# A change to a kernel

A Trainium2 kernel in Tile for eight cores. Each change is traced through the code before it is run; then its result is given, and at the end why.

## The inputs

From the reference program:

~~~python
D_MODEL = 1024
BATCH = 1
SEQ = 2048
DEPTH = 2
CHUNK = 64
HEAD_DIM = 64
RMS_EPS = 1e-6
ATTN_SCALE = HEAD_DIM ** -0.5
A_HEADS = 4
A_V_DIM = 2 * HEAD_DIM
A_QK = A_HEADS * 2 * HEAD_DIM
A_WIDTH = A_HEADS * A_V_DIM
A_Q_BLOCK = 128
B_HEADS = 8
B_KV_HEADS = 2
B_GROUP = B_HEADS // B_KV_HEADS
B_WIDTH = B_HEADS * HEAD_DIM
B_KV = B_KV_HEADS * HEAD_DIM
WINDOW = 128
WINDOW_CHUNKS = WINDOW // CHUNK
T5_BUCKETS = 32
T5_MAX_DIST = 128
C_HEADS = 16
C_WIDTH = C_HEADS * HEAD_DIM
C_LEFT_CHUNKS = 8
C_BAND = (C_LEFT_CHUNKS + 1) * CHUNK
C_REL_CLIP = 128
EVEN_SIZES = (A_QK, A_QK, A_WIDTH, A_WIDTH, B_WIDTH, B_KV, B_KV, B_WIDTH)
EVEN_IN = 2 * A_QK + 2 * A_WIDTH + 2 * B_WIDTH + 2 * B_KV
EVEN_OUT = A_WIDTH + B_WIDTH
ODD_IN = 4 * C_WIDTH
N_EVEN = (DEPTH + 1) // 2
N_ODD = DEPTH // 2
kernel_name = 'chunk_causal_hybrid_diffattn_swa_chunkattn'
_drawn_inputs = setup_float32
def setup_float32(seed: int = 0) -> dict:
    key = jax.random.key(0)
    ks = jax.random.split(key, 12)
    def nrm(k, shape, scale):
        return jax.random.normal(k, shape, jnp.float32) * scale
    return {
        'x': nrm(ks[0], (BATCH, SEQ, D_MODEL), 1.0),
        'norm_g': 1.0 + nrm(ks[1], (DEPTH, D_MODEL), 0.02),
        'final_g': 1.0 + nrm(ks[2], (D_MODEL,), 0.02),
        't5_table': nrm(ks[3], (T5_BUCKETS, A_HEADS + B_HEADS), 0.2),
        'w_in_even': nrm(ks[4], (N_EVEN, D_MODEL, EVEN_IN), D_MODEL ** -0.5),
        'w_out_even': nrm(ks[5], (N_EVEN, EVEN_OUT, D_MODEL), EVEN_OUT ** -0.5),
        'lam_params': nrm(ks[6], (N_EVEN, 4, HEAD_DIM), 0.1),
        'subln_g': 1.0 + nrm(ks[7], (N_EVEN, A_V_DIM), 0.02),
        'sinks': nrm(ks[8], (N_EVEN, B_HEADS), 0.5),
        'w_in_odd': nrm(ks[9], (N_ODD, D_MODEL, ODD_IN), D_MODEL ** -0.5),
        'w_out_odd': nrm(ks[10], (N_ODD, C_WIDTH, D_MODEL), C_WIDTH ** -0.5),
        'c_rel_bias': nrm(ks[11], (N_ODD, C_HEADS, 2 * C_REL_CLIP + 1), 0.2),
    }
def setup_float32(seed=0):
    import zlib
    import numpy as np
    out = dict(_drawn_inputs(seed))
    spreads = {}
    factors = {'norm_g': 4.019, 'final_g': 7.758, 'subln_g': 8.0, 'sinks': 64.0, 'c_rel_bias': 7.612}
    for name, (base, spread) in spreads.items():
        noise = np.random.default_rng([zlib.crc32(name.encode()), seed]).standard_normal(out[name].shape)
        drawn = base * np.exp(spread * noise) if base else spread * noise
        out[name] = jnp.asarray(drawn.astype(out[name].dtype))
    for name, factor in factors.items():
        out[name] = (out[name] * factor).astype(out[name].dtype)
    return out
def setup_inputs():
    return {k: jnp.asarray(v).astype(jnp.bfloat16) for k, v in setup_float32(0).items()}
~~~

## The kernel

This version passes the check below. Parts that the changes do not touch are left out, as marked.

~~~python
import math
from contextlib import ExitStack
import numpy as np
import concourse.bass as bass
from concourse import mybir
from concourse.libnrt import ArmIdentity
from concourse.kernels.custom_comms.operand import get_peer_info
F16, BF, F32 = mybir.dt.float16, mybir.dt.bfloat16, mybir.dt.float32
AF, OP, AX, ET = mybir.ActivationFunctionType, mybir.AluOpType, mybir.AxisListType, mybir.EngineType
G = [list(range(8))]
NEG = -60000.0
EPS = 1e-6
# ... lines 13 to 33 left out
def kernel(tc, ins, outs):
# ... lines 35 to 39 left out
    PSUM = bass.MemoryType.PSUM
    V, S, T, P = nc.vector, nc.scalar, nc.tensor, nc.gpsimd
# ... lines 42 to 63 left out
    c_id = nc.inline_tensor(np.stack([np.eye(128), np.eye(128)[::-1]], 1).astype(f16), name="idn")
# ... lines 65 to 68 left out
    gat = [nc.dram_tensor(f"gat{b}", [8, 128, 1024], BF) for b in range(2)]
    def toep(d, h, w, n):
        full = d[:, :]
        return bass.AP(tensor=full.tensor, offset=0, ap=[[1, 128], [w, h], [1, n]])
    with (
        tc.tile_pool(name="po", bufs=2, space=PSUM) as po,
        tc.tile_pool(name="cst", bufs=1) as cst,
        tc.tile_pool(name="reg", bufs=1) as reg,
        tc.tile_pool(name="wk", bufs=2) as wk,
    ):
        ps = {}
        def psum_narrow():
# ... lines 81 to 83 left out
            ps["one"] = ps["stack"].enter_context(tc.tile_pool(name="pn", bufs=6, space=PSUM, reuse_waits="tile"))
        def psum_wide():
            ps["stack"].close()
            ps["stack"] = ExitStack()
            ps["two"] = ps["stack"].enter_context(tc.tile_pool(name="pw", bufs=2, space=PSUM, reuse_waits="tile"))
            ps["one"] = ps["stack"].enter_context(tc.tile_pool(name="pn", bufs=2, space=PSUM, reuse_waits="tile"))
        def bank(shape, dt=F32):
            return ps["two"].tile(shape, dt, name="bank", tag="bank")
        def one(shape, dt=F32):
            return ps["one"].tile(shape, dt, name="one", tag="one")
        def rev(ap):
            return bass.AP(tensor=ap.tensor, offset=ap.offset + 127, ap=[*ap.ap[:-1], [-1, 128]])
        psum_narrow()
        def small(shape, dt=F32):
            return po.tile(shape, dt, name="sm", tag="o")
        def bc(ap, n=128):
            return ap.broadcast_to([128, n])
        ij = cst.tile([128, 2, 128], F16, name="ij")
        idn, J = ij[:, 0, :], ij[:, 1, :]
        wrm = cst.tile([128, 512], F16, name="wrm")
        P.memset(wrm[:], 0.0)
        mhalf = cst.tile([128, 4], F32, name="mhalf")
        P.memset(mhalf[:], -0.5)
        warm = cst.tile([128, 4], F32, name="warm")
        S.activation(out=warm[:], in_=mhalf[:], func=AF.Exp)
# ... lines 109 to 114 left out
        def check_rows(ls, n, vt, np_, name):
# ... lines 116 to 128 left out
            fl = wk.tile([1, 1], mybir.dt.int32, name=name, tag="ckf")
            V.tensor_copy(out=fl[:], in_=pf[:])
            return fl
        def ok_of(fl):
            return nc.values_load(fl[0:1, 0:1], engines=[ET.PE, ET.Activation, ET.DVE, ET.Pool, ET.SP], min_val=0, max_val=128)
        def shift_of(rm, n, name):
            pc = small([128, 16])
            T.matmul(pc[:, 0:n], lhsT=ones[:], rhs=rm, start=True, stop=True)
            c = cst.tile([128, 1], F32, name=name)
            V.tensor_reduce(out=c[:], in_=pc[:, 0:n], axis=AX.X, op=OP.add)
            V.tensor_scalar(out=c[:], in0=c[:], scalar1=-1.0 / (128 * n), scalar2=None, op0=OP.mult)
            return c
        wo = cst.tile([128, 8, 1024], BF, name="wo")
        xres = cst.tile([128, 2, 1024], BF, name="xres")
# ... lines 143 to 145 left out
        wi = {s: reg.tile([128, 8, 1024], BF, name=f"wi{s}", offset=16384 * o) for s, o in ((1, 0), (2, 1))}
        def rstd_of(ss, n, scale, name):
            t = wk.tile([128, 4], F32, name=name + "t", tag="rst")
            r = wk.tile([128, 4], F32, name=name + "r", tag="rsr", bufs=3)
            P.tensor_scalar(out=t[:, :n], in0=ss, scalar1=scale, scalar2=EPS, op0=OP.mult, op1=OP.add)
            P.tensor_tensor(out=r[:, :n], in0=t[:, :n], in1=mhalf[:, :n], op=OP.pow)
            return r
        with tc.tile_pool(name="l0", bufs=1) as l0:
# ... lines 154 to 156 left out
            xh = reg.tile([128, 1024], BF, name="xh", offset=73728)
            xns = [reg.tile([128, 1024], F16, name=f"xn{i}", offset=75776 + 2048 * i) for i in range(4)]
            wB = l0.tile([128, 8, 1280], BF, name="wB")
            hTB = l0.tile([128, 8, 384], F16, name="hTB")
# ... lines 161 to 201 left out
            nc.scalar.dma_start(out=t5h[:], in_=ins["t5_table"][:, bass.ds(hd, 1)])
            nc.scalar.dma_start(out=ohAt[:], in_=c_ohA[bass.ds(par, 1), :, :].rearrange("o a b -> (o a) b"))
# ... lines 204 to 210 left out
            nc.sync.dma_start(out=xres[:], in_=ins["x"][0, bass.ds(pid * 256, 256), :].rearrange("(t p) d -> p t d", p=128))
            nc.sync.dma_start(out=xh[:], in_=ins["x"][0, bass.ds(((pid + 7) % 8) * 256 + 128, 128), :])
            nc.sync.dma_start(out=mkAt[:], in_=c_mkA[bass.ds(par, 1), :, :].rearrange("o a b -> (o a) b"))
# ... lines 214 to 216 left out
            nc.sync.dma_start(out=kB[64:66, :, :], in_=c_mkB[bass.ds(pid, 1)].rearrange("o r k n -> (o r) k n"))
            for i in range(0, 2080, 512):
                n = min(512, 2080 - i)
                nc.sync.dma_start(out=zv[:, i:i + n], in_=wrm[:, 0:n])
            nc.sync.dma_start(out=wB[:], in_=w0[:, 2048:3328].rearrange("(t p) c -> p t c", p=128))
            P.memset(vA[:, :, :, 128:130], 1.0)
            P.memset(kB[0:64, :, 320:384], 0.0)
            P.memset(vB[:, :, :, 64:65], 2.0)
# ... lines 225 to 231 stand in the diff
            g0 = l0.tile([128, 8], F32, name="g0")
            V.tensor_copy(out=g0[:], in_=pgm[:])
            psA = small([1, 512])
            T.matmul(psA[:], lhsT=t5h[:], rhs=ohAt[:], start=True, stop=True)
            farA = l0.tile([1, 1], F32, name="farA")
            V.tensor_copy(out=farA[:], in_=psA[:, 0:1])
            V.tensor_scalar(out=vtA[:], in0=psA[:], scalar1=farA[:], scalar2=None, op0=OP.subtract)
            nc.sync.dma_start(out=dA[:, :], in_=vtA[:])
            psB = small([8, 320])
# ... lines 241 to 251 left out
            V.tensor_tensor(out=BA[:], in0=BAr[:], in1=mkAt[:], op=OP.add)
            nc.sync.dma_start(out=BB[:, :, 0:192], in_=toep(dB, 8, 320, 192))
            P.memset(BB[:, :, 192:256], NEG)
            P.memset(BB[64:128, :, 128:192], NEG)
            P.memset(BB[0:64, :, 0:64], NEG)
            xcnt = [0]
            def norm_tiles(srcs, dve=()):
                xl = []
                n = len(srcs)
                ss = wk.tile([128, 4], F32, name="ss", bufs=3)
                for i in range(n):
                    if i in dve:
                        V.tensor_tensor_reduce(out=xns[(xcnt[0] + i) % 4][:], in0=srcs[i], in1=srcs[i], scale=1.0, scalar=0.0, op0=OP.mult, op1=OP.add, accum_out=ss[:, i:i + 1])
                    else:
                        S.activation(out=xns[(xcnt[0] + i) % 4][:], in_=srcs[i], func=AF.Square, accum_out=ss[:, i:i + 1])
                rs = rstd_of(ss[:, 0:n], n, 1.0 / 1024, "rx")
                for i in range(n):
                    t = xns[xcnt[0] % 4]
                    xcnt[0] += 1
                    V.tensor_scalar(out=t[:], in0=srcs[i], scalar1=rs[:, i:i + 1], scalar2=None, op0=OP.mult)
                    xl.append(t)
                return xl
            def transp(xl, dst, lo):
                n = len(xl) * 128
                per = 4 if n <= 256 else 2
                for dp in range(8 // per):
                    pt = one([128, per, n], F16)
                    for k in range(per):
                        for t, xn in enumerate(xl):
                            d = dp * per + k
                            T.transpose(pt[:, k, t * 128:(t + 1) * 128], xn[:, d * 128:(d + 1) * 128], idn)
                    for k in range(per):
                        d = dp * per + k
                        if dp % 2:
                            S.activation(out=dst(d), in_=pt[:, k, lo:n], func=AF.Copy, scale=g0[:, d:d + 1])
                        else:
                            V.tensor_scalar(out=dst(d), in0=pt[:, k, lo:n], scalar1=g0[:, d:d + 1], scalar2=None, op0=OP.mult)
            def projA(c):
# ... lines 290 to 297 left out
                S.copy(out=kA[:, bass.ds(par, 1), 2 * c:2 * c + 2, :].rearrange("p o j k -> p (o j k)"), in_=pk[:])
                V.tensor_copy(out=vA[:, bass.ds(par, 1), 2 * c:2 * c + 2, 0:128].rearrange("p o j k -> p (o j) k"), in_=pv[:])
                if c < 2:
                    V.tensor_copy(out=kS[:, cs], in_=pk[:])
            xp = norm_tiles([xa[:, i, :] for i in (0, 1)], (1,))
            for c in range(4):
                transp(xp, lambda d: hT[:, d, c * 256:(c + 1) * 256], 0)
                if c < 3:
                    xp = norm_tiles([xa[:, 2 * c + 2 + i, :] for i in range(2)])
                projA(c)
            with tc.collective(replica_groups=G, shared_outs=[kA[:], vA[:]], sems=1, stream="kv") as cc:
                for arm in tc.SwitchCoreId([ET.Pool], n=128):
                    r = arm.logical % 8
                    pr = r % 2
                    cc.remote_dma(kA[:, pr], kA[:, pr], remote_sem=cc.sems[0], **route(arm, r, r ^ 1, False))
                    cc.remote_dma(vA[:, pr], vA[:, pr], remote_sem=cc.sems[0], **route(arm, r, r ^ 1, True))
                cc.wait_inc(cc.sems[0], 16, acquire=[kA[:], vA[:]])
            sub = l0.tile([128, 128], F32, name="sub")
            V.tensor_scalar(out=sub[:], in0=sgl[:], scalar1=0.4, scalar2=None, op0=OP.mult)
            lpp = l0.tile([128, 2, 64], F32, name="lpp")
            V.tensor_tensor(out=lpp[:], in0=lpt[:, :, 0, :], in1=lpt[:, :, 1, :], op=OP.mult)
            lps = l0.tile([128, 2], F32, name="lps")
            V.tensor_reduce(out=lps[:], in_=lpp[:], axis=AX.X, op=OP.add)
            lpe = l0.tile([128, 2], F32, name="lpe")
# ... lines 322 to 327 stand in the diff
                for d in range(8):
                    T.matmul(pq[:], lhsT=wA[:, d, 0, :], rhs=hT[:, d, cs], start=(d == 0), stop=(d == 7))
                V.tensor_scalar(out=qA[:, cs], in0=pq[:], scalar1=0.125, scalar2=None, op0=OP.mult)
            def a_gate(c):
                pg = one([128, 4, 128])
                for t in range(4):
                    j = c * 4 + t
                    for d in range(8):
                        T.matmul(pg[:, t, :], lhsT=hT[:, d, j * 128:(j + 1) * 128], rhs=wA[:, d, 3, :], start=(d == 0), stop=(d == 7))
                th = wk.tile([128, 4, 128], F32, name="th", tag="th", bufs=1)
                S.activation(out=th[:], in_=pg[:], func=AF.Tanh, scale=0.5)
                V.scalar_tensor_tensor(out=th[:], in0=th[:], scalar=1.0, in1=pg[:], op0=OP.add, op1=OP.mult)
                P.tensor_tensor(out=gA[:, c * 4:(c + 1) * 4, :], in0=th[:], in1=sub[:].unsqueeze(1).broadcast_to([128, 4, 128]), op=OP.mult)
            with tc.manual_schedule(engines={ET.PE}):
# ... lines 342 to 344 left out
                for m in range(2):
                    sm = one([128, 512])
                    T.matmul(sm[:], lhsT=qA[m * 64:m * 64 + 64, 0:128], rhs=kS[m * 64:m * 64 + 64, :], start=True, stop=True)
                    V.tensor_reduce(out=rmA[:, m:m + 1], in_=sm[:], axis=AX.X, op=OP.max)
                a_gate(0)
                ncA = shift_of(rmA[:], 2, "ncA")
                a_gate(1)
            S.activation(out=EBA[:], in_=rev(BA[:].rearrange("p (a q) -> p a q", a=3)), func=AF.Exp)
# ... lines 353 to 360 stand in the diff
            for tl in (wo, wi[1], wi[2]):
                P.tensor_copy(out=tl[:, 0, 0:1], in_=vA[:, 0, 0, 0:1])
            nc.sync.dma_start(out=wo[:], in_=ins["w_out_even"][0].rearrange("(t p) c -> p t c", p=128))
            ld_w1(1)
            ld_w1(2)
            wi[0] = reg.tile([128, 8, 1024], BF, name="wi0", offset=32768)
            wi[3] = reg.tile([128, 8, 1024], BF, name="wi3", offset=49152)
            wo1 = reg.tile([128, 8, 1024], BF, name="wo1", offset=65536)
            ld_w1(0)
            ld_w1(3)
            nc.sync.dma_start(out=wo1[:], in_=ins["w_out_odd"][0].rearrange("(t p) c -> p t c", p=128))
            def b_q(ct):
                pq = one([128, 256])
                for d in range(8):
                    T.matmul(pq[:], lhsT=wB[:, d, ct * 128:(ct + 1) * 128], rhs=hTB[:, d, 64:320], start=(d == 0), stop=(d == 7))
                for e in range(2):
# ... lines 377 to 379 left out
                    if ct % 2 == 0:
                        V.tensor_scalar(out=dst, in0=src, scalar1=0.125, scalar2=None, op0=OP.mult)
                    else:
                        S.mul(out=dst, in_=src, mul=0.125)
            def b_k():
                pk = one([128, 320])
# ... lines 386 to 397 left out
            def b_g(b):
                pg = one([128, 512])
                for d in range(8):
                    T.matmul(pg[:], lhsT=hTB[:, d, 64 + b * 128:192 + b * 128], rhs=wB[:, d, 768:1280], start=(d == 0), stop=(d == 7))
                th = wk.tile([128, 512], F32, name="thB", tag="th", bufs=1)
# ... lines 403 to 405 left out
            def b_sample():
                for kv in range(2):
                    sp = one([128, 2, 256])
# ... lines 409 to 419 left out
            def b_st(u):
                b, kv = units[u]
                st = bank([128, 2, 4, 128])
# ... lines 423 to 425 left out
                pt = wk.tile([128, 2, 4, 128], BF, name="ptB", tag="pt", bufs=4)
                S.activation(out=pt[:], in_=st[:], func=AF.Exp)
                V.tensor_tensor(out=pt[:], in0=pt[:], in1=EBB[:, kv], op=OP.mult)
                return pt
            mixBs = [hTB[:].rearrange("p d q -> p (d q)")[:, b * 512:(b + 1) * 512] for b in range(2)]
            def b_fin(o4, es, ls, gate, mix):
                V.scalar_tensor_tensor(out=ls.unsqueeze(2), in0=es.unsqueeze(2), scalar=2.0, in1=o4[:, :, 64:65], op0=OP.mult, op1=OP.add)
# ... lines 433 to 435 left out
                V.tensor_tensor(out=tb[:], in0=o4[:, :, 0:64], in1=l4[:].unsqueeze(2).broadcast_to([128, 4, 64]), op=OP.mult)
                V.tensor_tensor(out=mix, in0=tb[:].rearrange("p a b -> p (a b)"), in1=gate, op=OP.mult)
            def b_pv(u, pt):
                b, kv = units[u]
                o4 = po.tile([128, 4, 65], F32, name="o4", tag="o")
                for i in range(4):
                    T.matmul(o4[:, i, :], lhsT=pt[:, 0, i, :], rhs=vB[:, b, kv, :], start=True, stop=False)
                    T.matmul(o4[:, i, :], lhsT=pt[:, 1, i, :], rhs=vB[:, b + 1, kv, :], start=False, stop=True)
                b_fin(o4, esB[:, kv * 4:kv * 4 + 4], lsB[:, u * 4:u * 4 + 4], gB[:, b, kv * 256:(kv + 1) * 256], mixBs[b][:, kv * 256:(kv + 1) * 256])
            def b_out(b):
                pt = small([128, 4, 128], F16)
                for ct in range(4):
                    T.transpose(pt[:, ct, :], mixBs[b][:, ct * 128:(ct + 1) * 128], idn)
                S.copy(out=mixTB[:, :, b * 128:(b + 1) * 128], in_=pt[:])
            def b_slow():
                qv = qB[:].rearrange("p k b i q -> p (k b i q)")
                kv_ = kB[:].rearrange("p k n -> p (k n)")
                bv = BB[:].rearrange("p h s -> p (h s)")
                vv = vB[:].rearrange("p t k e -> p t (k e)")
                with tc.For_i(0, 2) as kv:
# ... lines 456 to 482 stand in the diff
                            T.matmul(o4[:, i, :], lhsT=pt[:, 1, i, :], rhs=vv[:, b + 1, bass.ds(kv * 65, 65)], start=False, stop=True)
                        ls = wk.tile([128, 4], F32, name="lsS", tag="mxB", bufs=4)
                        b_fin(o4, es[:], ls[:], gB[:, b, bass.ds(kv * 256, 256)], mixBs[b][:, bass.ds(kv * 256, 256)])
                for b in range(2):
                    b_out(b)
            psum_wide()
            ao = {}
            def a_qk(dst, m, kb, qs):
                T.matmul(dst, lhsT=kA[m * 64:m * 64 + 64, kb % 2, kb // 2, :], rhs=qA[m * 64:m * 64 + 64, qs], start=True, stop=True, skip_group_check=True)
            def a_st(j, c):
# ... lines 493 to 495 left out
                st = bank([128, 2, 4, 128])
                for x in range(n):
                    for m in range(2):
                        a_qk(st[:, m, x, :], m, 4 * c + x, slice(j * 128, (j + 1) * 128))
                pt = wk.tile([128, 2, 4, 128], BF, name="ptA", tag="pt", bufs=4)
                S.activation(out=pt[:, :, 0:n, :], in_=st[:, :, 0:n, :], func=AF.Exp, bias=ncA[:])
                x0 = max(0, near0 - 4 * c)
                if x0 < n:
                    o = 4 * c + x0 - (2 * j - 1)
                    V.tensor_tensor(out=pt[:, :, x0:n, :], in0=pt[:, :, x0:n, :], in1=EBA[:, o:o + n - x0, :].unsqueeze(1).broadcast_to([128, 2, n - x0, 128]), op=OP.mult)
# ... lines 506 to 516 left out
            def a_fin(o2, ls, gate, ma):
# ... lines 518 to 529 left out
                rs = rstd_of(so[:], 1, 1.0 / 128, "ro")
# ... lines 531 to 536 left out
            def a_slow():
# ... lines 538 to 541 left out
                with tc.For_i(0, 8) as j:
# ... lines 543 to 545 left out
                    for m in range(2):
                        mp = slice(m * 64, m * 64 + 64)
                        mx = wk.tile([128, 2], F32, name="amx", tag="amx")
                        nm = wk.tile([128, 1], F16, name="anm", tag="anm")
                        for gi in range(2):
                            sp = bank([128, 2, 512])
# ... lines 552 to 557 left out
                        for gi in range(2):
                            st = bank([128, 8, 128])
# ... lines 560 to 579 left out
            with tc.manual_schedule(engines={ET.PE}):
# ... lines 581 to 589 left out
                fl = check_rows(lsA[:].rearrange("p a b -> p (a b)"), 16, vtA[:], 1, "okA")
# ... lines 591 to 594 left out
            okA = ok_of(fl)
            with tc.If(okA < 128):
                a_slow()
            with tc.collective(replica_groups=G, shared_outs=[aR[:]], sems=1, stream="a2a") as cc:
                inc = cc.remote_dma_broadcast_einops(aR[:], aS[:], remote_sem=cc.sems[0], rearrange="R p S f -> S p R f")
                cc.wait_inc(cc.sems[0], inc, acquire=[aR[:]])
            with tc.manual_schedule(engines={ET.PE}):
# ... lines 602 to 605 left out
                b_g(1)
                bst = [b_st(0), b_st(1)]
                b_pv(0, bst[0])
                bst.append(b_st(2))
                b_pv(1, bst[1])
                bst.append(b_st(3))
                b_pv(2, bst[2])
                b_pv(3, bst[3])
# ... lines 614 to 622 stand in the diff
            P.memset(BC[64:128, :, 192:256], NEG)
            x1 = l1.tile([128, 2, 1024], F32, name="x1")
            g1 = l1.tile([128, 1024], BF, name="g1")
            nc.sync.dma_start(out=g1[:], in_=ins["norm_g"][1:2, :].broadcast_to([128, 1024]))
            gf = l1.tile([128, 1024], BF, name="gf")
            nc.sync.dma_start(out=gf[:], in_=ins["final_g"].rearrange("(o d) -> o d", o=1).broadcast_to([128, 1024]))
            kC = [l1.tile([128, 8, 256], F16, name=f"kC{i}") for i in range(3)]
            vC = [l1.tile([128, 2, 16, 65], F16, name=f"vC{i}") for i in range(3)]
            qC = l1.tile([128, 8, 256], F16, name="qC")
            EBC = l1.tile([128, 2, 2, 8, 128], BF, name="EBC")
# ... lines 633 to 635 left out
            gC = l1.tile([128, 2, 1024], F16, name="gC")
            hT1 = l1.tile([128, 8, 256], F16, name="hT1")
            mixT = hT1
            fin = xres
            nc.sync.dma_start(out=mr[:], in_=c_mrC[bass.ds(pid, 1), :].broadcast_to([128, 2]))
            P.memset(M0[:], 0.0)
            P.memset(M0[64:128, 0:64], NEG)
            for t in range(2):
                P.tensor_scalar(out=MR[:, t, :], in0=ones[:], scalar1=mr[:, t:t + 1], scalar2=None, op0=OP.mult)
            P.memset(vC[2][:, :, :, 64:65], 2.0)
            def add_norm(py, xin, gain, xout, dst, name):
                ss = wk.tile([128, 4], F32, name="ss", bufs=3)
                xg = (gC[:].rearrange("p a b -> p (a b)") if name == "r1" else wo[:, 0:2, :].rearrange("p a b -> p (a b)")).bitcast(F32)
                hs = [slice(half * 512, (half + 1) * 512) for half in range(2)]
                for half in range(2):
# ... lines 651 to 681 stand in the diff
                    else:
                        V.tensor_copy(out=dst, in_=pt[:])
            def c_v(b):
                for half in range(2):
                    pv = one([128, 512])
                    for d in range(8):
                        T.matmul(pv[:], lhsT=hT1[:, d, b * 128:(b + 1) * 128], rhs=wi[2][:, d, half * 512:(half + 1) * 512], start=(d == 0), stop=(d == 7))
                    dst = vC[2][:, b, half * 8:half * 8 + 8, 0:64]
                    if half:
                        V.tensor_copy(out=dst, in_=pv[:].rearrange("p (h e) -> p h e", h=8))
                    else:
                        S.copy(out=dst, in_=pv[:].rearrange("p (h e) -> p h e", h=8))
            def c_qk(wt, dst, scale):
                for hp in range(0, 8, 2):
                    pk = one([128, 2, 256])
                    for e in range(2):
                        for d in range(8):
                            T.matmul(pk[:, e, :], lhsT=wt[:, d, (hp + e) * 128:(hp + e + 1) * 128], rhs=hT1[:, d, :], start=(d == 0), stop=(d == 7))
                    if hp % 4 == 0:
# ... lines 701 to 713 stand in the diff
                    for arm in tc.SwitchCoreId([ET.Pool], n=128):
                        r = arm.logical % 8
                        for tl, pat in ((kC, "p h k -> p (h k)"), (vC, "p b h e -> p (b h e)")):
                            for k in (1, 2):
                                src = zv[:, :] if tl is vC and r + k > 7 else tl[2][:].rearrange(pat)
                                cc.remote_dma(tl[2 - k][:].rearrange(pat), src, remote_sem=cc.sems[0], **route(arm, r, (r + k) % 8, k == 2))
                    cc.wait_inc(cc.sems[0], 32, acquire=outs_)
# ... lines 721 to 734 stand in the diff
            fifth = {0: 4, 1: 5}
            def kc(kb, hp, e):
                return kC[kb // 2][e * 64:e * 64 + 64, hp, (kb % 2) * 128:(kb % 2 + 1) * 128]
            def qc(b, hp, e):
                return qC[e * 64:e * 64 + 64, hp, b * 128:(b + 1) * 128]
            def c_st(g, i):
                b, hf = grp[g]
                st = bank([128, 2, 4, 128])
                hp = hf * 4 + i - 1
                ents = [(fifth[b], hf * 4 + x) for x in range(4)] if i == 0 else [(kb, hp) for kb in main[b]]
                for x, (kb, h_) in enumerate(ents):
                    for e in range(2):
                        T.matmul(st[:, e, x, :], lhsT=kc(kb, h_, e), rhs=qc(b, h_, e), start=True, stop=True, skip_group_check=True)
                pt = wk.tile([128, 2, 4, 128], BF, name="ptC", tag="p5" if i == 0 else "pt", bufs=4)
                S.activation(out=pt[:], in_=st[:], func=AF.Exp, bias=ncC[:])
                if i == 0:
                    V.tensor_tensor(out=pt[:], in0=pt[:], in1=EBC[:, 1, :, hf * 4:hf * 4 + 4, :], op=OP.mult)
                else:
                    V.memset(pt[0:64, :, 0, 64:128], 0.0)
                    V.tensor_tensor(out=pt[:, :, 3, :], in0=pt[:, :, 3, :], in1=EBC[:, 0, :, hp, :], op=OP.mult)
# ... lines 755 to 769 left out
            def c_fin(b, hg, o4):
# ... lines 771 to 774 left out
                V.tensor_tensor(out=tb[:], in0=o4[:, :, 0:64], in1=l4[:].unsqueeze(2).broadcast_to([128, 4, 64]), op=OP.mult)
                mx = wk.tile([128, 256], F16, name="mixC", tag="mixC", bufs=3)
                V.tensor_tensor(out=mx[:], in0=tb[:].rearrange("p a b -> p (a b)"), in1=gC[:, b, hg * 256:(hg + 1) * 256], op=OP.mult)
                c_tq.append((step[0], b, hg, mx))
            c_tq, step = [], [0]
            def c_tr():
                _, b, hg, mx = c_tq.pop(0)
                pt = small([128, 2, 128], F16)
# ... lines 783 to 796 stand in the diff
                vv = [v[:].rearrange("p b h e -> p b (h e)") for v in vC]
                bv = BC[:].rearrange("p h s -> p (h s)")
                with tc.For_i(0, 8) as hp:
                    o2 = po.tile([128, 2, 65], F32, name="o2c", tag="o")
                    qt = wk.tile([128, 128], F16, name="qts", tag="qts", bufs=1)
                    V.tensor_copy(out=qt[:], in_=qv[:, bass.ds(hp * 256 + b * 128, 128)])
                    kt = wk.tile([128, 3, 256], F16, name="kts", tag="hn")
                    for t in range(3):
                        V.tensor_copy(out=kt[:, t, :], in_=kv_[t][:, bass.ds(hp * 256, 256)])
                    for e in range(2):
                        ep = slice(e * 64, e * 64 + 64)
# ... lines 808 to 810 left out
                        def add(dst, i, tr):
                            kb = b + i
                            ts = ([(M0[:], idn)] if i == 0 else []) + ([(MR[:, kb // 2, :], idn)] if kb < 4 else [])
                            ts += [(bv[:, bass.ds(hp * 512 + e * 256 + (i - 3) * 128, 128)], J)] if i >= 3 else []
                            for tl, perm in ts:
                                T.matmul(dst, lhsT=tl if tr else perm, rhs=perm if tr else tl, start=False, stop=True, skip_group_check=True)
                        sp = bank([128, 5, 128])
                        for i in range(5):
                            T.matmul(sp[:, i, :], lhsT=qs, rhs=kk(b + i), start=True, stop=True, skip_group_check=True)
                            add(sp[:, i, :], i, False)
                        nm = wk.tile([128, 1], F16, name="cnm", tag="cnm")
                        V.tensor_reduce(out=nm[:], in_=sp[:].rearrange("p a b -> p (a b)"), axis=AX.X, op=OP.max, negate=True)
                        st = bank([128, 5, 128])
                        for i in range(5):
                            T.matmul(st[:, i, :], lhsT=kk(b + i), rhs=qs, start=True, stop=True, skip_group_check=True)
                            add(st[:, i, :], i, True)
                            T.matmul(st[:, i, :], lhsT=bc(nm[:]), rhs=idn, start=False, stop=True, skip_group_check=True)
                        pt = wk.tile([128, 5, 128], BF, name="ptS", tag="pt", bufs=4)
                        S.activation(out=pt[:], in_=st[:], func=AF.Exp)
                        for i in range(5):
                            kb = b + i
                            T.matmul(o2[:, e, :], lhsT=pt[:, i, :], rhs=vv[kb // 2][:, kb % 2, bass.ds(hp * 130 + e * 65, 65)], start=(i == 0), stop=(i == 4))
                    l2 = wk.tile([128, 2], F32, name="l2c")
                    V.reciprocal(out=l2[:].unsqueeze(2), in_=o2[:, :, 64:65])
                    tb = wk.tile([128, 2, 64], F32, name="tbc", tag="tb")
                    V.tensor_tensor(out=tb[:], in0=o2[:, :, 0:64], in1=l2[:].unsqueeze(2).broadcast_to([128, 2, 64]), op=OP.mult)
                    mx = wk.tile([128, 128], F16, name="mixS", tag="mixC", bufs=3)
                    V.tensor_tensor(out=mx[:], in0=tb[:].rearrange("p a b -> p (a b)"), in1=gC[:, b, bass.ds(hp * 128, 128)], op=OP.mult)
                    pt = small([128, 128], F16)
# ... lines 840 to 861 stand in the diff
                    if c_tq and c_tq[0][0] <= step[0] - 2:
# ... lines 863 to 908 stand in the diff
~~~

## The check

Each version is built for the chip and then run in the instruction-level simulator with its race detector on. The run must end, and the outputs must be finite and agree with the reference within bounds. A version can fail by a data race, a semaphore race, a deadlock, NaN or inf, wrong values, a read of memory that it has not written, or a refusal by the build. The simulator fills memory that was never written with NaN and refuses most reads of bytes that still belong to an earlier tile. Tile gives a tile its slot at its first write; tiles of one tag take their slots in the order in which the code first writes them, while other ready work may be reordered; a deadlock over slots is found when the kernel is built.

## Change 1, to the kernel above

~~~diff
--- before.py
+++ after.py
@@ -225,7 +225,7 @@
             P.memset(vB[64:128, 2, :, :], 0.0)
             V.memset(qB[64:66], 1.0)
             pw = one([128, 512])
-            for i in range(20):
+            for i in range(26):
                 T.matmul(pw[:], lhsT=wrm[:, 0:128], rhs=wrm[:], start=True, stop=True)
             pgm = small([128, 8])
             T.matmul(pgm[:], lhsT=g8[:], rhs=idn[0:8, 0:8], start=True, stop=True)
@@ -322,6 +322,8 @@
             S.activation(out=lpe[:], in_=lps[:], func=AF.Exp)
             lam = l0.tile([128, 1], F32, name="lam")
             V.scalar_tensor_tensor(out=lam[:], in0=lpe[:, 0:1], scalar=0.2, in1=lpe[:, 1:2], op0=OP.add, op1=OP.subtract)
+            xb = norm_tiles([xh[:], xres[:, 0, :], xres[:, 1, :]])
+            transp(xb, lambda d: hTB[:, d, 0:320], 64)
             def q_proj(c):
                 cs = slice(c * 512, (c + 1) * 512)
                 pq = one([128, 512])
@@ -353,8 +355,6 @@
             for kv in range(2):
                 for blk in range(2):
                     S.activation(out=EBB[:, kv, blk], in_=rev(BB[:, kv * 4:kv * 4 + 4, blk * 128:(blk + 1) * 128]), func=AF.Exp)
-            xb = norm_tiles([xh[:], xres[:, 0, :], xres[:, 1, :]])
-            transp(xb, lambda d: hTB[:, d, 0:320], 64)
             w1 = ins["w_in_odd"][0]
             def ld_w1(s):
                 nc.sync.dma_start(out=wi[s][:], in_=w1[:, s * 1024:(s + 1) * 1024].rearrange("(t p) c -> p t c", p=128))
@@ -456,27 +456,29 @@
                     for b in range(2):
                         def bias(i, lo, n):
                             return bv[:, bass.ds(kv * 1024 + i * 256 + lo, n)]
-                        sp = bank([128, 4, 256])
+                        mx = wk.tile([128, 4], F32, name="mxB", tag="mxB", bufs=4)
                         for i in range(4):
-                            T.matmul(sp[:, i, 0:192], lhsT=qv[0:66, bass.ds(kv * 1024 + b * 512 + i * 128, 128)], rhs=kv_[0:66, bass.ds(kv * 384 + b * 128, 192)], start=True, stop=False)
-                            T.matmul(sp[:, i, 0:192], lhsT=J, rhs=bias(i, 0, 192), start=False, stop=True)
+                            if i % 2 == 0:
+                                sp = one([128, 2, 256])
+                            T.matmul(sp[:, i % 2, 0:192], lhsT=qv[0:66, bass.ds(kv * 1024 + b * 512 + i * 128, 128)], rhs=kv_[0:66, bass.ds(kv * 384 + b * 128, 192)], start=True, stop=False)
+                            T.matmul(sp[:, i % 2, 0:192], lhsT=J, rhs=bias(i, 0, 192), start=False, stop=True)
+                            if i % 2 == 1:
+                                V.tensor_reduce(out=mx[:, i - 1:i + 1], in_=sp[:, :, 0:192], axis=AX.X, op=OP.max)
                         es = wk.tile([128, 4], F32, name="esS", tag="mxB", bufs=4)
                         V.tensor_tensor(out=es[:], in0=snk[:, bass.ds(kv * 4, 4)], in1=nsB[:, bass.ds(kv * 4, 4)], op=OP.add)
-                        mx = wk.tile([128, 4], F32, name="mxB", tag="mxB", bufs=4)
-                        V.tensor_reduce(out=mx[:], in_=sp[:, :, 0:192], axis=AX.X, op=OP.max)
                         V.tensor_tensor(out=mx[:], in0=mx[:], in1=es[:], op=OP.max)
                         nm = wk.tile([128, 4], F16, name="nmB", tag="nmB", bufs=4)
                         V.tensor_scalar(out=nm[:], in0=mx[:], scalar1=-1.0, scalar2=None, op0=OP.mult)
                         V.tensor_tensor(out=es[:], in0=es[:], in1=nm[:], op=OP.add)
                         S.activation(out=es[:], in_=es[:], func=AF.Exp)
-                        st = bank([128, 2, 4, 128])
+                        pt = wk.tile([128, 2, 4, 128], BF, name="ptB", tag="pt", bufs=4)
                         for blk in range(2):
-                            T.matmul(st[:, blk], lhsT=kv_[0:66, bass.ds(kv * 384 + b * 128 + blk * 128, 128)], rhs=qv[0:66, bass.ds(kv * 1024 + b * 512, 512)], start=True, stop=True, skip_group_check=True)
+                            st = one([128, 4, 128])
+                            T.matmul(st[:], lhsT=kv_[0:66, bass.ds(kv * 384 + b * 128 + blk * 128, 128)], rhs=qv[0:66, bass.ds(kv * 1024 + b * 512, 512)], start=True, stop=True, skip_group_check=True)
                             for i in range(4):
-                                T.matmul(st[:, blk, i, :], lhsT=bias(i, blk * 128, 128), rhs=J, start=False, stop=True, skip_group_check=True)
-                                T.matmul(st[:, blk, i, :], lhsT=bc(nm[:, i:i + 1]), rhs=idn, start=False, stop=True, skip_group_check=True)
-                        pt = wk.tile([128, 2, 4, 128], BF, name="ptB", tag="pt", bufs=4)
-                        S.activation(out=pt[:], in_=st[:], func=AF.Exp)
+                                T.matmul(st[:, i, :], lhsT=bias(i, blk * 128, 128), rhs=J, start=False, stop=True, skip_group_check=True)
+                                T.matmul(st[:, i, :], lhsT=bc(nm[:, i:i + 1]), rhs=idn, start=False, stop=True, skip_group_check=True)
+                            S.activation(out=pt[:, blk], in_=st[:], func=AF.Exp)
                         o4 = po.tile([128, 4, 65], F32, name="o4s", tag="o")
                         for i in range(4):
                             T.matmul(o4[:, i, :], lhsT=pt[:, 0, i, :], rhs=vv[:, b, bass.ds(kv * 65, 65)], start=True, stop=False)
@@ -614,9 +616,6 @@
                 fl = check_rows(lsB[:], 16, vtB[:], 8, "okB")
                 b_out(0)
                 b_out(1)
-            okB = ok_of(fl)
-            with tc.If(okB < 128):
-                b_slow()
         with tc.tile_pool(name="l1", bufs=1) as l1:
             BC = l1.tile([128, 16, 256], F16, name="BC")
             nc.sync.dma_start(out=BC[:], in_=toep(dC, 16, 384, 256))
@@ -651,31 +650,36 @@
                     V.tensor_tensor(out=xout[half], in0=py[half], in1=xin[:, hs[half]], op=OP.add)
                     S.activation(out=dst[:, hs[half]], in_=xout[half], func=AF.Square, accum_out=ss[:, half:half + 1])
                 for half in range(2):
-                    V.tensor_tensor(out=xg[:, hs[half]], in0=xout[half], in1=gain[:, hs[half]], op=OP.mult)
+                    V.scalar_tensor_tensor(out=xg[:, hs[half]], in0=xout[half], scalar=32.0, in1=gain[:, hs[half]], op0=OP.mult, op1=OP.mult)
                 sq = wk.tile([128, 4], F32, name="sq")
-                P.tensor_tensor(out=sq[:, 0:1], in0=ss[:, 0:1], in1=ss[:, 1:2], op=OP.add)
-                rs = rstd_of(sq[:, 0:1], 1, 1.0 / 1024, name)
+                P.tensor_scalar(out=sq[:, 0:1], in0=ss[:, 0:1], scalar1=ss[:, 1:2], scalar2=1024 * EPS, op0=OP.add, op1=OP.add)
+                rs = wk.tile([128, 4], F32, name=name + "r", tag="rsr", bufs=3)
+                P.tensor_tensor(out=rs[:, 0:1], in0=sq[:, 0:1], in1=mhalf[:, 0:1], op=OP.pow)
                 V.tensor_scalar(out=dst[:, hs[0]], in0=xg[:, hs[0]], scalar1=rs[:, 0:1], scalar2=None, op0=OP.mult)
                 S.activation(out=dst[:, hs[1]], in_=xg[:, hs[1]], func=AF.Copy, scale=rs[:, 0:1])
             hns = []
             psum_narrow()
             pys = [[one([128, 512]) for half in range(2)] for b in range(2)]
-            with tc.manual_schedule(engines={ET.PE}):
+            def o_proj():
                 for cts in ((4, 5, 6, 7), (0, 1, 2, 3)):
                     for b in range(2):
                         for half in range(2):
                             for ct in cts:
                                 lhsT = aR[:, 2 * ct + b, :] if ct < 4 else mixTB[:, ct - 4, b * 128:(b + 1) * 128]
                                 T.matmul(pys[b][half][:], lhsT=lhsT, rhs=wo[:, ct, half * 512:(half + 1) * 512], start=(ct == 4), stop=(ct == 3))
-            for b in range(2):
+            okB = ok_of(fl)
+            with tc.manual_schedule(engines={ET.PE}):
+                o_proj()
+            with tc.If(okB < 128):
+                b_slow()
+                o_proj()
+            def h1T(b):
                 hn = wk.tile([128, 1024], F16, name="hn", tag="hn")
                 add_norm([y[:] for y in pys[b]], xres[:, b, :], g1, [x1[:, b, 0:512], x1[:, b, 512:1024]], hn[:], "r1")
-                hns.append(hn)
-            def h1T(b):
                 for half in range(2):
-                    pt = one([128, 4, 128], F16)
+                    pt = small([128, 4, 128], F16)
                     for d in range(4):
-                        T.transpose(pt[:, d, :], hns[b][:, (half * 4 + d) * 128:(half * 4 + d + 1) * 128], idn)
+                        T.transpose(pt[:, d, :], hn[:, (half * 4 + d) * 128:(half * 4 + d + 1) * 128], idn)
                     dst = hT1[:, half * 4:half * 4 + 4, b * 128:(b + 1) * 128]
                     if half:
                         S.copy(out=dst, in_=pt[:])
@@ -701,13 +705,13 @@
                         V.tensor_scalar(out=dst[:, hp:hp + 2, :], in0=pk[:], scalar1=scale, scalar2=None, op0=OP.mult)
                     else:
                         S.mul(out=dst[:, hp:hp + 2, :], in_=pk[:], mul=scale)
-            for a in range(2):
-                for e in range(2):
-                    S.activation(out=EBC[:, a, e], in_=rev(BC[:].rearrange("p (x e) s -> p x e s", e=2)[:, :, e, a * 128:(a + 1) * 128]), func=AF.Exp)
             h1T(0)
             c_v(0)
             h1T(1)
             c_qk(wi[1], kC[2], 1.0)
+            for a in range(2):
+                for e in range(2):
+                    S.activation(out=EBC[:, a, e], in_=rev(BC[:].rearrange("p (x e) s -> p x e s", e=2)[:, :, e, a * 128:(a + 1) * 128]), func=AF.Exp)
             def halo():
                 outs_ = [kC[0][:], kC[1][:], vC[0][:], vC[1][:]]
                 with tc.collective(replica_groups=G, shared_outs=outs_, sems=1, stream="halo") as cc:
@@ -721,14 +725,25 @@
             c_v(1)
             halo()
             c_qk(wi[0], qC, 0.125)
+            def c_gate(b, half):
+                hs = slice(half * 512, (half + 1) * 512)
+                pg = one([128, 512])
+                for d in range(8):
+                    T.matmul(pg[:], lhsT=hT1[:, d, b * 128:(b + 1) * 128], rhs=wi[3][:, d, hs], start=(d == 0), stop=(d == 7))
+                th = wk.tile([128, 512], F32, name="thC", tag="th", bufs=1)
+                S.activation(out=th[:], in_=pg[:], func=AF.Tanh, scale=0.5)
+                V.scalar_tensor_tensor(out=gC[:, b, hs], in0=th[:], scalar=1.0, in1=pg[:], op0=OP.add, op1=OP.mult)
             rmC = l1.tile([128, 16], F32, name="rmC")
-            for hq in range(2):
-                for e in range(2):
-                    sm = one([128, 4, 128])
-                    for x in range(4):
-                        T.matmul(sm[:, x, :], lhsT=qC[e * 64:e * 64 + 64, hq * 4 + x, 0:128], rhs=kC[2][e * 64:e * 64 + 64, hq * 4 + x, 0:128], start=True, stop=True)
-                    V.tensor_reduce(out=rmC[:, hq * 8 + e * 4:hq * 8 + e * 4 + 4], in_=sm[:], axis=AX.X, op=OP.max)
-            ncC = shift_of(rmC[:], 16, "ncC")
+            with tc.manual_schedule(engines={ET.PE}):
+                for hq in range(2):
+                    for e in range(2):
+                        sm = one([128, 4, 128])
+                        for x in range(4):
+                            T.matmul(sm[:, x, :], lhsT=qC[e * 64:e * 64 + 64, hq * 4 + x, 0:128], rhs=kC[2][e * 64:e * 64 + 64, hq * 4 + x, 0:128], start=True, stop=True)
+                        V.tensor_reduce(out=rmC[:, hq * 8 + e * 4:hq * 8 + e * 4 + 4], in_=sm[:], axis=AX.X, op=OP.max)
+                c_gate(0, 0)
+                ncC = shift_of(rmC[:], 16, "ncC")
+                c_gate(0, 1)
             psum_wide()
             grp = [(b, hf) for b in range(2) for hf in range(2)]
             main = {0: (0, 1, 2, 3), 1: (1, 2, 3, 4)}
@@ -783,14 +798,15 @@
                 for e in range(2):
                     T.transpose(pt[:, e, :], mx[:, e * 128:(e + 1) * 128], idn)
                 V.tensor_copy(out=mixT[:, hg * 2:hg * 2 + 2, b * 128:(b + 1) * 128], in_=pt[:])
+            def c_proj_half(b, half):
+                py = one([128, 512])
+                for d in range(8):
+                    T.matmul(py[:], lhsT=mixT[:, d, b * 128:(b + 1) * 128], rhs=wo1[:, d, half * 512:(half + 1) * 512], start=(d == 0), stop=(d == 7))
+                return py[:]
+            def c_norm(b, ys):
+                add_norm(ys, x1[:, b, :], gf, ys, fin[:, b, :], "r2")
             def c_proj(b):
-                pys = []
-                for half in range(2):
-                    py = one([128, 512])
-                    for d in range(8):
-                        T.matmul(py[:], lhsT=mixT[:, d, b * 128:(b + 1) * 128], rhs=wo1[:, d, half * 512:(half + 1) * 512], start=(d == 0), stop=(d == 7))
-                    pys.append(py[:])
-                add_norm(pys, x1[:, b, :], gf, pys, fin[:, b, :], "r2")
+                c_norm(b, [c_proj_half(b, 0), c_proj_half(b, 1)])
             def c_slow(b):
                 qv = qC[:].rearrange("p h q -> p (h q)")
                 kv_ = [k[:].rearrange("p h q -> p (h q)") for k in kC]
@@ -840,22 +856,24 @@
                     T.transpose(pt[:], mx[:], idn)
                     V.tensor_copy(out=mixT[:, bass.ds(hp, 1), b * 128:(b + 1) * 128].rearrange("p o q -> p (o q)"), in_=pt[:])
             def c_send(b):
+                engs = [ET.Pool, ET.SP] + ([ET.Activation] if b else [])
                 with tc.collective(replica_groups=G, shared_outs=[gat[b][:, :, :]], sems=7, stream=f"gath{b}") as cc:
-                    for arm in tc.SwitchCoreId([ET.Pool, ET.SP], n=128):
+                    for arm in tc.SwitchCoreId(engs, n=128):
                         r = arm.logical % 8
                         if r > 0:
                             cc.remote_dma(gat[b][r], fin[:, b, :], remote_sem=cc.sems[r - 1], **route(arm, r, 0, False))
                         else:
                             cc.wait_entry_barrier(synchronizes=[])
                             nc.sync.dma_start(out=out[0, b * 128:(b + 1) * 128, :], in_=fin[:, b, :])
-                            for rr in range(1, 8):
+                            for rr in (1, 3, 5, 7, 4, 2, 6):
+                                q = nc.scalar if b and rr in (2, 5, 6) else nc.sync
                                 cc.wait_inc(cc.sems[rr - 1], 8, acquire=[gat[b][rr]])
-                                nc.sync.dma_start(out=out[0, rr * 256 + b * 128:rr * 256 + (b + 1) * 128, :], in_=gat[b][rr])
+                                q.dma_start(out=out[0, rr * 256 + b * 128:rr * 256 + (b + 1) * 128, :], in_=gat[b][rr])
             cp_, p5 = [], {}
             def c_pop():
                 g, i, pt = cp_.pop(0)
                 c_pv(g, i, p5[g], pt)
-            def c_group(g):
+            def c_group(g, extra={}):
                 for i in range(1, 5):
                     cp_.append((g, i, c_st(g, i)))
                     step[0] += 1
@@ -863,46 +881,37 @@
                         c_tr()
                     if len(cp_) > 2:
                         c_pop()
+                    if i in extra:
+                        extra[i]()
             def c_check(b):
                 return check_rows(lsC[:, b, :], 16, vtC[:], 16, f"okC{b}")
-            def c_finish(b, ok):
-                ok = ok_of(ok)
-                with tc.If(ok < 128):
-                    c_slow(b)
-                    c_proj(b)
-                c_send(b)
             def drain():
                 while cp_:
                     c_pop()
                 while c_tq:
                     c_tr()
-            def c_gate(b):
-                for half in range(2):
-                    hs = slice(half * 512, (half + 1) * 512)
-                    pg = one([128, 512])
-                    for d in range(8):
-                        T.matmul(pg[:], lhsT=hT1[:, d, b * 128:(b + 1) * 128], rhs=wi[3][:, d, hs], start=(d == 0), stop=(d == 7))
-                    th = wk.tile([128, 512], F32, name="thC", tag="th", bufs=1)
-                    S.activation(out=th[:], in_=pg[:], func=AF.Tanh, scale=0.5)
-                    V.scalar_tensor_tensor(out=gC[:, b, hs], in0=th[:], scalar=1.0, in1=pg[:], op0=OP.add, op1=OP.mult)
+            hold = {}
             with tc.manual_schedule(engines={ET.PE}):
-                c_gate(0)
                 for g in range(4):
                     p5[g] = c_st(g, 0)
-                c_gate(1)
                 c_group(0)
-                c_group(1)
-                c_group(2)
+                c_group(1, {1: lambda: c_gate(1, 0), 3: lambda: c_gate(1, 1)})
+                c_group(2, {3: lambda: hold.update(f=c_check(0))})
                 drain()
-            ok = c_check(0)
+            ok = ok_of(hold["f"])
+            with tc.If(ok < 128):
+                c_slow(0)
             with tc.manual_schedule(engines={ET.PE}):
-                c_proj(0)
-            c_finish(0, ok)
-            with tc.manual_schedule(engines={ET.PE}):
-                c_group(3)
+                ys = []
+                c_group(3, {1: lambda: ys.append(c_proj_half(0, 0)), 2: lambda: ys.append(c_proj_half(0, 1)), 3: lambda: c_norm(0, ys)})
                 drain()
-            ok = c_check(1)
+            c_send(0)
+            fl = c_check(1)
             with tc.manual_schedule(engines={ET.PE}):
                 c_proj(1)
-            c_finish(1, ok)
+            ok = ok_of(fl)
+            with tc.If(ok < 128):
+                c_slow(1)
+                c_proj(1)
+            c_send(1)
             ps["stack"].close()
~~~

### Trace

1. The hunks, in order.
 - Warm-up matmuls go from 20 to 26 into `pw`.
 - `norm_tiles`/`transp` for `hTB` move ahead of `q_proj`.
 - `b_slow` changes from two-bank `bank` tiles to one-bank `one` tiles, and reduces `mx` in pairs.
 - `ok_of(fl)` and the `If` with `b_slow()` leave the `l0` block.
 - `add_norm` folds the factor 32 and 1024*EPS.
 - `o_proj` becomes a function, run once, then again inside `If(okB < 128)` after `b_slow()`, now under `l1`.
 - `h1T` takes over the norm and uses `small` (tag "o").
 - The `EBC` exponentials move later.
 - `c_gate(b, half)` moves up and surrounds `shift_of`.
 - `c_proj` is split.
 - `c_send` adds the Activation queue for b=1 and reorders the peers.
 - `c_group` gains `extra`; the check, slow path, projection and send are reordered.

2. Warm-up: 26 matmuls, each start=True, write the one bank of `pw`. `wrm` is memset before them. Only the count changes.

3. Earlier `transp`: `xb` needs `xh`, `xres` (DMA, issued earlier) and `g0` (copied before projA). Four norm batches of two bring `xcnt` to 8, so `xb` uses `xns` 0, 1, 2. n = 384 gives per = 2, and `one([128,2,384], F16)` is 1536 bytes, inside a 2 KiB bank. It writes `hTB[:, d, 0:320]` from columns 64:384. The later readers `b_q`, `b_k`, `b_v` and `b_g` still follow.

4. `b_slow` shapes: `sp` is [128,2,256] F32, 2048 bytes, one bank. i=0 allocates, i=1 reduces into `mx[:, 0:2]`; i=2 allocates, i=3 reduces into `mx[:, 2:4]`. All four columns exist before the max with `es`. `st` is [128,4,128] F32, one bank. Its start=True matmul covers all 512 columns, then biases are added per i. `pt[:, blk]` is written for both blk. Tag "mxB" has 4 buffers and `mx`, `es`, `ls` take 3. The arithmetic is the same.

5. PSUM in the new place: `psum_narrow` gives "one" 6 banks, plus 2 of `po`, 8 in all. `pys` holds four of the six until `add_norm`. `b_slow` rotates `sp`, `sp`, `st`, `st` through the other two. Each is consumed by a reduction or an exp before reuse. PSUM slots do not block. The second `o_proj` restarts each group at ct=4 with start=True, so the sums are rebuilt rather than doubled.

6. SBUF in the new place. `b_slow` calls `b_fin(..., mixBs[b][...])` and `b_out(b)`. `mixBs` is `hTB[:].rearrange(...)` and `hTB = l0.tile([128, 8, 384], F16, name="hTB")`. The `with tc.tile_pool(name="l0", bufs=1) as l0:` header stands at the same indentation as `with tc.tile_pool(name="l1", bufs=1) as l1:`, so `l0` ends before `l1` opens. Previously `b_slow()` stood inside `l0`. Now its call follows `BC = l1.tile(...)`, the BC DMA, `g1`, `gf`, the `M0`, `MR` and `vC[2]` writes. Does `hTB` still own its bytes then?

7. Sizes per partition. In `l0`, `wB` is 8*1280*2 = 20480 bytes and `hTB` is 6144, first of the printed large tiles. In `l1`: `BC` 8192, `x1` 8192, `g1` and `gf` 4096 together, `kC` 12288, `vC` 12480, `qC` 4096, `EBC` 8192, `gC` 4096, `hT1` 4096. That is over 65000 bytes in a pool opened where `l0` was closed, since `cst`, `reg` and `wk` stay open below. The two pools share address space, so `l1` tiles fall on `l0` bytes, `hTB` very likely included. The homes of `qB`, `kB`, `BB` and `vB` are in lines left out; `hTB` alone is enough for the question.

8. Follow it through the scheduler. A tile's release depends on all its accessors. The accessors of `hTB` include the writes in `b_fin` and the transposes in `b_out` that `b_slow` makes, inside the `If`. Tiles of `l1` over `l0` bytes, such as the BC load or the `P.memset(vC[2]...)`, need that release before their first write. They stand before the `If` in program order, and the block is one discrete unit coming after them. The early `l1` write then waits for the `hTB` release, the release waits for the `If`, and the `If` waits behind the earlier `l1` work: a cycle, whichever way the branch would go at run time. Were the release instead fixed at the close of `l0`, `b_slow` would touch bytes of other tiles or a closed pool. Both readings are bad; the first matches a dependency-based release.

9. `add_norm`: xg = 32*x*g, and rs = (sum + 1024*EPS)^-0.5. With mean = sum/1024, 32/sqrt(sum + 1024*EPS) = 1/sqrt(mean + EPS). The Pool operands are SBUF. In r1, `xg` uses `gC` as scratch, and `c_gate(0, ..)` writes `gC` only afterwards.

10. `c_gate(1, 0)` and `c_gate(1, 1)` run in group 1 and read `hT1[:, d, 128:256]`. `mixT` is `hT1`, but group 0/1 transposes write columns 0:128. Writes to 128:256 begin after `c_fin` for b=1, past group 1. No overlap.

11. `c_check(0)` at i=3 of group 2: with a lag of two, (1,3) pops at i=1 and (1,4) at i=2, so every b=0 row sum precedes the check. In group 3 the two `one` slots of the wide layout hold both `ys` halves until `c_norm` at i=3, and nothing else takes a "one" there. `c_slow(0)` runs after `drain()`, so the `pt` slots are free.

12. `c_send(1)`: each peer rr keeps its own semaphore rr-1 and waits for 8; the order 1,3,5,7,4,2,6 covers each once. Each DMA reads the `gat[b][rr]` it acquired. The routing helper lines are left out; no defect shows.

13. Weighing: arithmetic, PSUM slots and the C pipeline hold. The move of `b_slow()` beyond the life of `l0` does not. The forecast is a slot cycle found while scheduling, with an access to another tile's bytes as the next possibility, and a plain refusal after that.

Verdict before the run: it deadlocks (chance of passing: 10 in 100).

### Result

The version deadlocked.

~~~text
concourse.bass_interp.DeadlockException: Deadlock detected!
Tile one_2081 (needed by I-2068, BassTileLoopBlock from kernel.py::455) is waiting for a slot of tag 'one' (without tag= or offset=, a tile's tag is its name) of pool 'pn' (bufs=6); only 4 of that tag's slots are held (by one_2014, one_2015, one_2016, one_2017), but this control-flow block can't start until as many are free as its body uses.
If the tiles on a line above must be live at the same time, raise bufs= for their tag or give some of them another tag.
Core 0 deadlocked waiting for tile slot one_2081 (space=PSUM, bytes=262144, tag=Some("one_pn_2012")) in instruction I-2068
Core 0, ins I-2199, InstMatmult from kernel.py::448 deadlocked waiting for instruction I-2138, InstTensorTensor from kernel.py::437 to complete in instruction I-2199
Core 0, ins I-2199, InstMatmult from kernel.py::448 deadlocked waiting for instruction I-2183, InstMatmult from kernel.py::484 to start in instruction I-2199
Core 0, ins I-2200, InstMatmult from kernel.py::448 deadlocked waiting for instruction I-2138, InstTensorTensor from kernel.py::437 to complete in instruction I-2200
Core 0, ins I-2200, InstMatmult from kernel.py::448 deadlocked waiting for instruction I-2183, InstMatmult from kernel.py::484 to start in instruction I-2200
Core 0, ins I-2200, InstMatmult from kernel.py::448 deadlocked waiting for instruction I-2199, InstMatmult from kernel.py::448 to start in instruction I-2200
Core 0, ins I-2201, InstMatmult from kernel.py::448 deadlocked waiting for instruction I-2200, InstMatmult from kernel.py::448 to start in instruction I-2201
Core 0, ins I-2202, InstMatmult
~~~

## Trying a fix

The loop block at kernel.py::455, `tc.For_i(0, 2) as kv` in `b_slow`, waits for tag 'one': the pool has 6 slots, and one_2014 to one_2017 hold 4. Those are the four `pys` tiles, written by the first `o_proj()` and still needed by `add_norm` after the `If`. The body has two `sp` and two `st` per `b`, eight tiles, so its demand exceeds the two free slots. As the message puts it, this loop block needs its slots free at entry, contrary to step 5. The other lines, cut at the end, wait behind it. `sp = one(` and `st = one(` beside live `pys` set it off. A repair needs slots free at entry: tag "o" has two, one bank each. Step 6's concern is mended too: `b_slow` reads `hTB` after `l0` closes, so the branch moves before that close.

~~~diff
--- before.py
+++ after.py
@@ -460,5 +460,5 @@
                         for i in range(4):
                             if i % 2 == 0:
-                                sp = one([128, 2, 256])
+                                sp = small([128, 2, 256])
                             T.matmul(sp[:, i % 2, 0:192], lhsT=qv[0:66, bass.ds(kv * 1024 + b * 512 + i * 128, 128)], rhs=kv_[0:66, bass.ds(kv * 384 + b * 128, 192)], start=True, stop=False)
                             T.matmul(sp[:, i % 2, 0:192], lhsT=J, rhs=bias(i, 0, 192), start=False, stop=True)
@@ -474,5 +474,5 @@
                         pt = wk.tile([128, 2, 4, 128], BF, name="ptB", tag="pt", bufs=4)
                         for blk in range(2):
-                            st = one([128, 4, 128])
+                            st = small([128, 4, 128])
                             T.matmul(st[:], lhsT=kv_[0:66, bass.ds(kv * 384 + b * 128 + blk * 128, 128)], rhs=qv[0:66, bass.ds(kv * 1024 + b * 512, 512)], start=True, stop=True, skip_group_check=True)
                             for i in range(4):
@@ -617,4 +617,19 @@
                 b_out(0)
                 b_out(1)
+            psum_narrow()
+            pys = [[one([128, 512]) for half in range(2)] for b in range(2)]
+            def o_proj():
+                for cts in ((4, 5, 6, 7), (0, 1, 2, 3)):
+                    for b in range(2):
+                        for half in range(2):
+                            for ct in cts:
+                                lhsT = aR[:, 2 * ct + b, :] if ct < 4 else mixTB[:, ct - 4, b * 128:(b + 1) * 128]
+                                T.matmul(pys[b][half][:], lhsT=lhsT, rhs=wo[:, ct, half * 512:(half + 1) * 512], start=(ct == 4), stop=(ct == 3))
+            okB = ok_of(fl)
+            with tc.manual_schedule(engines={ET.PE}):
+                o_proj()
+            with tc.If(okB < 128):
+                b_slow()
+                o_proj()
         with tc.tile_pool(name="l1", bufs=1) as l1:
             BC = l1.tile([128, 16, 256], F16, name="BC")
@@ -659,19 +674,4 @@
                 S.activation(out=dst[:, hs[1]], in_=xg[:, hs[1]], func=AF.Copy, scale=rs[:, 0:1])
             hns = []
-            psum_narrow()
-            pys = [[one([128, 512]) for half in range(2)] for b in range(2)]
-            def o_proj():
-                for cts in ((4, 5, 6, 7), (0, 1, 2, 3)):
-                    for b in range(2):
-                        for half in range(2):
-                            for ct in cts:
-                                lhsT = aR[:, 2 * ct + b, :] if ct < 4 else mixTB[:, ct - 4, b * 128:(b + 1) * 128]
-                                T.matmul(pys[b][half][:], lhsT=lhsT, rhs=wo[:, ct, half * 512:(half + 1) * 512], start=(ct == 4), stop=(ct == 3))
-            okB = ok_of(fl)
-            with tc.manual_schedule(engines={ET.PE}):
-                o_proj()
-            with tc.If(okB < 128):
-                b_slow()
-                o_proj()
             def h1T(b):
                 hn = wk.tile([128, 1024], F16, name="hn", tag="hn")
~~~

The loop then asks for no slot of tag 'one', and both "o" slots are free once the copies in `b_out` and the check are done. Inside, `sp`, `sp`, `st`, `st` and `o4` each end before a later tile must take their slot, so two suffice. `pys` keeps four banks, and the first `o_proj` still precedes the branch. The remaining risk is a second fault in the rearranged second layer or the three-queue `c_send`, which the deadlock would have hidden. Chance of passing: 77 in 100.

The patched version passed the check.

The run confirms the slot cause: five tiles per `b` pass through the two "o" slots. That both "o" slots are free at entry rests in part on left-out lines of `check_rows`, and the pass bears it out. The patch cures the fault, though it was not run on a chip. "Step 6's concern is mended too" is unproven: no message names `hTB`. Moving the branch before the close of `l0` gives up a part of the change, since the branch again stands before the `l1` set-up. No other printed place needs mending.

## Why change 1 failed

The message gives the rule for this loop block, none of whose tiles held a slot: it can start only once as many slots of the tag are free as its body uses. Ten "o" tiles in two slots pass, so the charge is not the bare count of tiles. Before the change the loop drew on `bank`, whose two slots nothing held across it, and `pys` was first written after the branch.

On a chip. The build stops while the instructions are being ordered, so no program exists and nothing reaches a chip.

The trace in hindsight. The deadlock was reached by a wrong cause. Step 8 decided it with an `hTB` release cycle between `l0` and `l1`, while the message names a slot only of tag `one` in PSUM.

Step 5 is false where it says "rotates `sp`, `sp`, `st`, `st` through the other two" and "PSUM slots do not block". Step 8 is false as the cause: the slot report names the loop block of `b_slow` waiting for a slot of tag `one`, not a cycle through the `hTB` release. Its link "the `If` waits behind the earlier `l1` work" does not follow, since no printed operand of the branch is an `l1` tile and other ready work may be reordered, so "Both readings are bad" is not shown. Step 13 is false: "PSUM slots and the C pipeline hold" fails for the slots, and "The move of `b_slow()` beyond the life of `l0` does not" is not the fault that the message reports. The patched version puts the branch back inside `l0`, so its pass does not show whether the move alone would stand.

Steps 7 and 8 rested on a guess that `l1` tiles fall on `hTB`. The pass settles the doubts on `add_norm`, `c_gate`, `c_check(0)` and `c_send` for this check.

To carry over. When a control-flow block, none of whose tiles holds a slot yet, draws on a tag of which tiles are held across it, compare the tag's free slots with the slots that its body uses of that tag, which can be fewer than its tiles. Here the loop block needed that many free before it started, and the expected rotation through the two free slots did not help.
